# A change to a kernel

A Trainium2 kernel in raw Bass. Each change is traced through the code before it is run; then its result is given, and at the end why.

## The inputs

From the reference program:

~~~python
D_MODEL = 2048
BATCH = 1
SEQ = 256
DEPTH = 2
DEC_BATCH = 8
DEC_SEQ = 1
PAST_LEN = 2048
PAGE_SIZE = 128
RW_HD = 64
RW_W = D_MODEL // 4
RW_HEADS = RW_W // RW_HD
RW_LORA_W = 64
RW_LORA_A = 64
RW_LORA_V = 32
RW_LORA_G = 128
RW_P = 3 * RW_W + RW_LORA_W + RW_LORA_A + RW_LORA_G
RW_GN_EPS = 64e-5
RET_V = 128
RET_QK = 64
RET_W = 3 * D_MODEL // 8
RET_HEADS = RET_W // RET_V
RET_P = 2 * RET_HEADS * RET_QK + 2 * RET_W
ML_V = 128
ML_QK = 64
ML_W = D_MODEL - RW_W - RET_W
ML_HEADS = ML_W // ML_V
ML_P = 2 * ML_HEADS * ML_QK + 2 * ML_W + 2 * ML_HEADS
ML_GATE_CAP = 15.0
MIX_W = RW_W + RET_W + ML_W
P_TOTAL = RW_P + RET_P + ML_P
D_FF = ((8 * D_MODEL + 3 * 256 - 1) // (3 * 256)) * 256
CHUNK = 128
ROPE_BASE = 10000.0
LN_EPS = 1e-5
NORM_EPS = 1e-6
ALPHA = (2 * DEPTH) ** 0.25
BETA = (8 * DEPTH) ** -0.25
kernel_name = 'hymba_rwkv7_retnet_mlstm_step'
~~~

The reference program's inputs, by name, type and shape:

~~~text
x_prompt: float32 [1, 256, 2048]
x_sample: float32 [8, 1, 2048]
state_rw_shift: float32 [2, 8, 2048]
state_rw_wkv: float32 [2, 8, 8, 64, 64]
state_ret: float32 [2, 8, 6, 64, 128]
state_ml_c: float32 [2, 8, 6, 64, 128]
state_ml_n: float32 [2, 8, 6, 64]
state_ml_m: float32 [2, 8, 6]
ln0_g: float32 [2048]
ln0_b: float32 [2048]
w_in: float32 [2, 2048, 6412]
rw_mu: float32 [2, 1792]
rw_w0: float32 [2, 512]
rw_w2: float32 [2, 64, 512]
rw_a0: float32 [2, 512]
rw_a2: float32 [2, 64, 512]
rw_g2: float32 [2, 128, 512]
rw_kk: float32 [2, 512]
rw_ka: float32 [2, 512]
rw_rk: float32 [2, 512]
rw_lnx_g: float32 [2, 512]
rw_lnx_b: float32 [2, 512]
rw_v0: float32 [1, 512]
rw_v1: float32 [1, 2048, 32]
rw_vmu: float32 [1, 32]
rw_v2: float32 [1, 32, 512]
ml_ib: float32 [2, 6]
ml_fb: float32 [2, 6]
ml_norm: float32 [2, 768]
w_out: float32 [2, 2048, 2048]
ln1_g: float32 [2, 2048]
ln1_b: float32 [2, 2048]
w_gate: float32 [2, 2048, 5632]
w_up: float32 [2, 2048, 5632]
w_down: float32 [2, 5632, 2048]
ln2_g: float32 [2, 2048]
ln2_b: float32 [2, 2048]
~~~

## The kernel

This version passes the check below. Parts that the changes do not touch are left out, as marked.

~~~python
import numpy as np
import concourse.bass as bass
from concourse import mybir
F32 = mybir.dt.float32
F32R = mybir.dt.float32r
ALU = mybir.AluOpType
ACT = mybir.ActivationFunctionType
AX = mybir.AxisListType
D = 2048
SEQ, NS = 256, 8
T = SEQ + NS
TW = T + NS
DEPTH = 2
KB = D // 128
CH = 128
NCH = SEQ // CH
RW_W, RW_HEADS, RW_HD = 512, 8, 64
RW_BLK = RW_W // 128
RW_P = 3 * RW_W + 64 + 64 + 128
RW_PB = RW_P // 128
AH, AP_, AV = 6, 3, 128
P_TOTAL = 6412
PAST = 2048
D_FF = 5632
FB = D_FF // 128
# ... lines 26 to 29 left out
GC = 512
RING = 4
PRM = [('rw_mu', RW_PB), ('rw_w0', 4), ('rw_a0', 4), ('rw_kk', 4), ('rw_ka', 4), ('rw_rk', 4), ('rw_lnx_g', 4),
       ('rw_lnx_b', 4), ('ml_norm', AH), ('ln1_g', KB), ('ln1_b', KB), ('ln2_g', KB), ('ln2_b', KB), ('rw_v0', 4)]
PRM_AT, _n = {}, 0
for _name, _rows in PRM:
    PRM_AT[_name] = _n
    _n += _rows
PRM_ROWS = _n
TAIL_SLABS = KB // 2
GROUP_SLABS = KB // 2
IN_GROUPS = 12
DOWN_SLABS = FB // 2
FF_GROUPS = D_FF // GC
# ... lines 44 to 46 left out
def constants():
    f = np.float32
    p, q = np.arange(128)[:, None], np.arange(128)[None, :]
    ident = (p == q)
# ... lines 51 to 56 left out
    first = ((p // 2 == q // 2) & (p < q))
# ... lines 58 to 89 left out
def build(nc, a, o):
    mm, tr = nc.tensor.matmul, nc.tensor.transpose
# ... lines 92 to 98 left out
    xh = put("x_hi", [128, KB, TW], F32R)
    xl = put("x_lo", [128, KB, TW], F32R)
# ... lines 101 to 104 left out
    prm2 = put("params", [128, 2, 128])
# ... lines 106 to 117 left out
    ident, halves, swap, ones = (base[:, i, :] for i in range(4))
    arena = here[0]
    def at(name, off, shape, dt=F32):
        assert arena + off + int(np.prod(shape[1:])) * 4 <= nc.sbuf_usable_end, name
        return nc.alloc_sbuf_tensor_at(name, shape, dt, offset=arena + off)
    BLK, BLW = T * 4, TW * 4
    O_H, O_L = 0, KB * BLK
    P_RET = 2 * KB * BLK
    P_MX = P_RET + 18 * BLW
    P_RAW = P_MX + 22 * BLK
# ... lines 128 to 149 left out
    def little(name, shape, dt=F32):
        t = at(name, small[0], shape, dt)
        small[0] += -(-int(np.prod(shape[1:])) * 4 // 32) * 32
        return t
# ... lines 154 to 160 stand in the diff
    ka1 = little("one_minus_ka", [128, 4])
    amid = little("rw_amid", [128, 4, NCH])
    namid = little("rw_namid", [128, 4, NCH])
    eamid = little("rw_eamid", [128, 4, NCH])
    wsam = little("rw_wsam", [128, 4, NS])
    enam = little("rw_enamid", [128, 4, NCH])
    eend = little("rw_eend", [128, 4, NCH])
# ... lines 168 to 173 stand in the diff
    zst = at("rw_state", P_RAW + 8192 + 6144, [128, 4, 64])
    tm = at("rw_t", P_T + 8 * BLK, [128, RW_HEADS, CH])
    ym = at("rw_tT", P_T + 8 * BLK + 4096, [128, RW_HEADS, CH])
# ... lines 177 to 181 left out
    usb = at("rw_u", O_H + 14592, [128, RW_W])
    yt = at("rw_y", O_L + 4352, [128, 4, T])
    lora = at("rw_lora", O_L + 8576, [128, 3, RW_W])
# ... lines 185 to 191 stand in the diff
    qs = at("a_qs", B0 + 3168, [128, AP_, T])
    ktok = at("a_ktok", B0 + 6336, [128, NCH, AP_ * 128])
    vtok = at("a_vtok", B0 + 9408, [128, NCH, AH * 128])
    ssb = at("a_scores", B0 + 15552, [128, 2, AH, CH])
    st = at("a_state", B0 + 21696, [128, 2, AP_, 128])
# ... lines 197 to 199 left out
    sq = at("a_squares", B0, [128, AH, T])
    assert B0 + 34176 <= P_END
# ... lines 202 to 208 stand in the diff
    kst = at("a_k_turned", B0 + 15552 + 1024, [AH * NS, AP_, 128])
    vst = at("a_v_streams", B0 + 6336, [AH * NS, NS, 128])
    msam = at("m_sample", P_RET, [128, AP_, NS, 128])
    rows = at("m_rows", B0 + 27840, [AH, 6, T])
    mnq = at("m_nq", P_RET + 12288 + 4 * BLK, [128, AP_, CH])
    mnt = at("m_ntmp", B0 + 26880, [128, AP_])
    mnc = at("m_ncols", B0 + 26912, [128, 2, AP_])
    mct = at("m_ct", B0 + 26944, [128, NCH, AH])
    msn = at("m_nsample", B0 + 27008, [128, AP_, NS])
# ... lines 218 to 222 left out
    ps = nc.alloc_psum_tensor("psum", [128, 8, 512], F32)
# ... lines 224 to 229 left out
    S = Names()
# ... lines 231 to 241 left out
    def col(l, name, i):
        return prm2[:, l % 2, PRM_AT[name] + i:PRM_AT[name] + i + 1]
# ... lines 244 to 261 left out
    def slab0(l, part):
        n = l * LAYER_SLABS
        for name, slabs in (('tail', TAIL_SLABS), ('in', IN_GROUPS * 8), ('out', 32), ('up', 16 * FF_GROUPS),
                            ('down', 4 * DOWN_SLABS)):
            if name == part:
                return n
            n += slabs
    def group0(l, part):
        n = 1 + l * LAYER_GROUPS
        for name, groups in (('tail', 1), ('in', IN_GROUPS), ('out', 8), ('up', 2 * FF_GROUPS), ('down', 4)):
            if name == part:
                return n
            n += groups
# ... lines 275 to 293 left out
    OUT_A = 20
# ... lines 295 to 297 left out
    class Parts:
        def __init__(self, plan_, one):
            self.i, self.one, self.goals, before = 0, one, {}, 0
            slabs = plan_['end'] // 8
# ... lines 302 to 311 left out
        def to(self, name):
            self.goal = self.goals[name]
            while self.i < self.goal:
                self.step()
            following = self.names.index(name) + 1
            if following < len(self.names):
                self.goal = self.goals[self.names[following]]
    block = nc.Block()
    with block:
        @block.sync
        def _(sp):
# ... lines 323 to 326 left out
            def load(s, j, src, k0, c0):
                free(s)
                sp.dma_start(raw[:, j % RING, :, :], src[:, k0:k0 + 2, ds(c0, GC)]).then_inc(raw_loaded[j % RING], 16)
            sp.wait_ge(S.raw_cleared, 1)
            sp.wait_ge(S.start_loaded, 48)
            for l in range(DEPTH):
                win = a['w_in'][l].rearrange("(k p) n -> p k n", p=128)
                c0 = IN_GROUPS * GC
                for j in range(TAIL_SLABS):
# ... lines 336 to 338 left out
                    sp.dma_start(rj[:, :, 0:262], win[:, 2 * j:2 * j + 2, c0:c0 + 262]).then_inc(raw_loaded[j % RING], 16)
                    sp.dma_start(rj[:, :, 288:294], win[:, 2 * j:2 * j + 2, c0 + 262:c0 + 268]).then_inc(tail_loaded[j % RING], 16)
# ... lines 341 to 365 stand in the diff
            sp.wait_ge(S.y_rows, 3)
            sp.dma_start(o['y_sample'][:, 0, :], y_tok[0:NS, 2, :]).then_inc(S.y_stored, 16)
            sp.wait_ge(S.y_stored, 48)
            sp.wait_ge(S.shift_stored, 32 * DEPTH)
            sp.wait_ge(S.rw_stored, 16 * 5 * DEPTH)
            sp.wait_ge(S.ret_stored, 16 * 4 * DEPTH)
            sp.wait_ge(S.ml_stored, 16 * 10 * DEPTH)
        @block.tensor
        def _(pe):
            def product(s, j, g, k0, last_k, bh, bl, nt, blocks=4, ready=None, setat=None):
                pe.wait_ge(S.lo_ready, s + 1)
                if k0 == 0 and g is not None:
                    pe.wait_ge(S.evacuated, g - 1)
                if setat is None:
                    setat = 4 * ((j // ((last_k + 1) // 2)) % 2)
                if ready is not None:
                    pe.wait_ge(S.x_ready, ready + (k0 // 4 + 2 if k0 else 1))
                for k in (k0, k0 + 1):
                    for n in range(blocks):
                        w0 = wh[:, j % RING, k - k0, 128 * n:128 * n + 128]
                        w1 = wl[:, j % RING, k - k0, 128 * n:128 * n + 128]
                        out = ps[:, setat + n, 0:nt]
                        mm(out, w1, bh[:, k, 0:nt], start=(k == 0), stop=False)
                        mm(out, w0, bl[:, k, 0:nt], start=False, stop=False)
                        last = mm(out, w0, bh[:, k, 0:nt], start=False, stop=(k == last_k))
                last.then_inc(S.slab_used, 1)
            def groups(s0, g0, bodies, kblocks, bh, bl, nt, ready=None, hidden=None):
                slabs = kblocks // 2
                with pe.Fori(0, bodies) as it:
                    for j in range(2 * slabs):
                        if hidden and j == slabs - 2:
                            pe.wait_ge(S.hidden_ready, hidden)
                        product(it * (2 * slabs) + (s0 + j), j, it * 2 + (g0 + j // slabs), 2 * (j % slabs),
                                kblocks - 1, bh, bl, nt, ready=ready if j < slabs else None)
# ... lines 400 to 411 left out
            class Behind:
# ... lines 413 to 415 left out
                def to(self, name):
                    while self.i < self.plan[name]:
                        k = self.i % self.kblocks
                        if k == 0:
                            pe.wait_ge(S.evacuated, self.g0 + self.i // self.kblocks)
                        if self.i == 4 and self.done:
                            pe.wait_ge(S.a_done, self.done)
                        kblock(self.s0 + self.i // 2, self.i % 2, k, 0, *self.b, 0, self.kblocks - 1)
                        self.i += 1
            def to_rows(src, n, w, bank0, sem):
# ... lines 426 to 442 stand in the diff
                        last = mm(ps[:, 1, 0:T], ones, SQ[:, b, :], start=(b == 0), stop=(b == KB - 1))
                last.then_inc(S.ln_sumsq_all, 1)
            pe.wait_ge(S.x_loaded, 48)
            for q in range(4):
# ... lines 447 to 450 left out
                for b in range(4):
                    bank = ps[:, 4 * (q % 2) + b]
# ... lines 453 to 455 left out
                    last = tr(bank[:, SEQ:T], x_tok[0:NS, 2, f:f + 128], ident[0:NS, 0:NS])
                last.then_inc(S.x_turned, 1)
# ... lines 458 to 464 stand in the diff
                kT = (lambda p: src[:, AP_ + p, :])
                vT = (lambda h: src[:, 2 * AP_ + h, :])
# ... lines 467 to 480 left out
                for c in range(NCH):
                    for h in range(AH):
                        r = slice(64 * (h % 2), 64 * (h % 2) + 64)
                        bank, hc = hb(h, 4 + 2 * c, 128)
# ... lines 485 to 487 left out
                for c in range(NCH):
# ... lines 489 to 493 left out
                    for h in range(AH):
                        r = slice(64 * (h % 2), 64 * (h % 2) + 64)
                        bank, hc = hb(h, 4, 128)
# ... lines 497 to 559 left out
            for l in range(DEPTH):
# ... lines 561 to 603 left out
                for c in range(NCH):
# ... lines 605 to 614 left out
                    for q in range(2):
# ... lines 616 to 618 left out
                        for what, lhs0 in ((0, 18), (1, 4)):
                            if q:
                                pe.wait_ge(S.rw_pairs_taken, 4 * n + 1 + what)
                            for e in range(4):
                                h = 4 * q + e
                                r = slice(64 * (h % 2), 64 * (h % 2) + 64)
                                bank = 4 + 2 * what + e % 2
# ... lines 626 to 633 left out
                    for h in range(RW_HEADS):
                        r = slice(64 * (h % 2), 64 * (h % 2) + 64)
                        bank, hc = hb(h, 4, 128)
# ... lines 637 to 663 left out
                    for h in range(RW_HEADS):
                        r = slice(64 * (h % 2), 64 * (h % 2) + 64)
                        hc = slice(64 * h, 64 * h + 64)
                        bank, oc = hb(h, 6, 64)
# ... lines 668 to 761 left out
                pe.wait_ge(S.a_done, 2 * l + 2)
                for g in range(4):
                    s = slab0(l, 'out') + OUT_A + 3 * g
                    if g:
# ... lines 766 to 773 stand in the diff
            pe.wait_ge(S.x_ready, 10 * DEPTH + 5)
            to_rows(lambda b: R[:, b, 0:128], KB, 128, 0, S.y_turned)
# ... lines 776 to 779 left out
        def _(act):
            own = Own(act, S.act_steps)
            A = nc.scalar.activation
            def hi4(s0, pieces=None):
                for j in range(RING):
                    act.wait_ge(raw_loaded[j], s0 * 4 + 16)
# ... lines 786 to 790 left out
            def his(s0, n):
                with act.Fori(0, n // RING) as it:
                    hi4(it * RING + s0)
# ... lines 794 to 797 left out
            def behind(l, first, dst, d0, plan_):
                base_ = slab0(l, 'in') + 8 * first
                def one(i):
                    if i % 8 == 7:
# ... lines 802 to 807 stand in the diff
                return Parts(plan_, one)
            def tail_pieces(l, turn):
# ... lines 810 to 812 left out
            act.dma_start(x_tok[:, 0:2, 0:D // 2], xp[:, :, 0:D // 2]).then_inc(S.x_loaded, 16)
            act.dma_start(x_tok[0:NS, 2, :], a['x_sample'][:, 0, :]).then_inc(S.x_loaded, 16)
            act.dma_start(x_tok[:, 0:2, D // 2:D], xp[:, :, D // 2:D]).then_inc(S.start_loaded, 16)
# ... lines 816 to 825 left out
            def norm_parts(n, gam_, bet_, last=False, ahead=None):
                for q in range(4):
                    qs_, Rq = slice(4 * q, 4 * q + 4), quarter(n, q)
                    act.wait_ge(S.ln_centered, 4 * n + q + 1)
                    A(SQ[:, qs_, :], Rq, ACT.Square).then_inc(S.ln_squared, 1)
                act.wait_ge(S.ln_sumsq_all, n + 1)
                A(ln_m[:, :], ps[:, 1, 0:T], ACT.Sqrt, bias=eps[:, 0:1], scale=1.0 / D).then_inc(S.ln_std, 1)
                for i, (b0, b1) in enumerate(PIECES):
                    act.wait_ge(S.ln_scaled, 5 * n + i + 1)
                    Rp = piece(n, i)
                    for b in range(b1 - b0):
                        ins = A(Rp[:, b, :], Rp[:, b, :], ACT.Identity, scale=gam_(b0 + b), bias=bet_(b0 + b))
                    if last:
                        ins.then_inc(S.x_ready, 1)
                    else:
                        own(ins)
                        A(xh[:, b0:b1, 0:T], Rp, ACT.Copy).then_inc(S.x_hi_ready, 1)
# ... lines 843 to 865 stand in the diff
                    act.wait_ge(S.a_turned, 2 * n + c + 1)
                    A(ktok[:, c, :], ps[:, 4, 0:384], ACT.Copy)
# ... lines 868 to 895 left out
                a0 = 10 if ml else 4
# ... lines 897 to 903 stand in the diff
            hi4(0, tail_pieces(0, 0))
            norm_parts(0, lambda b: prm0[:, b:b + 1], lambda b: prm0[:, 16 + b:17 + b], ahead=0)
# ... lines 906 to 918 stand in the diff
                A(mx[0:64, 12, :], mx[0:64, 12, :], ACT.Tanh)
# ... lines 920 to 961 left out
                for c in range(NCH):
# ... lines 963 to 984 left out
                    bg.to(f'u{c}')
# ... lines 986 to 1005 stand in the diff
                act.wait_ge(S.rw_gn_sum, 2 * l + 2)
                A(ln_s[0:RW_HEADS, :], ps[0:RW_HEADS, 4, 0:T], ACT.Sqrt, bias=eps[0:RW_HEADS, 2:3],
                  scale=1.0 / RW_HD).then_inc(S.rw_gn_std, 1)
                bg.to('gnsp')
# ... lines 1010 to 1039 stand in the diff
                own(A(rows[:, 0, :], rows[:, 0, :], ACT.Tanh, bias=mlb2[:, 0:1], scale=1.0 / CAP))
                own(A(rows[:, 1, :], rows[:, 1, :], ACT.Tanh, bias=mlb2[:, 1:2], scale=1.0 / CAP))
                own(A(rows[:, 1, :], rows[:, 1, :], ACT.Sigmoid, scale=CAP))
                A(rows[:, 1, :], rows[:, 1, :], ACT.Ln).then_inc(S.m_logf, 1)
# ... lines 1044 to 1048 left out
                A(men[:, :], rows[:, 2, :], ACT.Exp, scale=-1.0).then_inc(S.m_rows_e, 1)
                act.wait_ge(S.m_exp_in, l + 1)
                for h in range(AH):
                    for c in range(NCH):
# ... lines 1053 to 1072 stand in the diff
                    hi4(s + 4)
                    act.wait_ge(S.slab_used, s + 4)
                    act.wait_ge(S.gated, it + (l * FF_GROUPS + 1))
# ... lines 1076 to 1081 left out
                norm_parts(2 * l + 2, lambda b: col(l, 'ln2_g', b), lambda b: col(l, 'ln2_b', b), last=l + 1 == DEPTH,
                           ahead=l + 1 if l + 1 < DEPTH else None)
# ... lines 1084 to 1089 left out
        def _(dve):
# ... lines 1091 to 1099 left out
            def lo4(s0, slots=range(RING)):
                for j in slots:
                    dve.wait_ge(S.hi_ready, s0 + (j + 1))
                    TT(wl[:, j, :, :], raw[:, j, :, :], wh[:, j, :, :].bitcast(F32), ALU.subtract).then_inc(S.lo_ready, 1)
            def evacuate(used, what):
                dve.wait_ge(S.slab_used, used)
                what().then_inc(S.evacuated, 1)
            def lo1(s):
                dve.wait_ge(S.hi_ready, s + 1)
                TT(wl[:, s % RING, :, :], raw[:, s % RING, :, :], wh[:, s % RING, :, :].bitcast(F32),
                   ALU.subtract).then_inc(S.lo_ready, 1)
            def out_part(l, i):
                s0, g0 = slab0(l, 'out'), group0(l, 'out')
# ... lines 1113 to 1118 stand in the diff
                    dve.wait_ge(S.evacuated, g0 + q + 1)
                    own(STT(R1[q][:, :, :], xl[:, qs_, 0:T].bitcast(F32), ALPHA, R1[q][:, :, :], ALU.mult, ALU.add))
                if i >= OUT_A and (i - OUT_A) % 3 == 2:
                    q = (i - OUT_A) // 3
                    dve.wait_ge(S.slab_used, s0 + i + 1)
                    b0 = 4 * ((q + 1) % 2)
                    TT(R1[q][:, :, :], R1[q][:, :, :], ps[:, b0:b0 + 4, 0:T], ALU.add).then_inc(S.evacuated, 1)
                    dve.wait_ge(S.evacuated, g0 + 4 + q + 1)
# ... lines 1127 to 1133 left out
            def residual_x(blk, count):
                Rb = R[:, ds(blk, 4), :]
                TS(Rb, xh[:, ds(blk, 4), 0:T].bitcast(F32), ALPHA, None, ALU.mult).then_inc(S.resid_part, 1)
                dve.wait_ge(S.resid_part, count * 2 + 1)
                STT(Rb, xl[:, ds(blk, 4), 0:T].bitcast(F32), ALPHA, Rb, ALU.mult, ALU.add).then_inc(S.resid_part, 1)
                dve.wait_ge(S.resid_part, count * 2 + 2)
            def residual_group(used, blk, set_, count, g):
                Rb = R[:, ds(blk, 4), :]
                dve.wait_ge(S.slab_used, used)
                TT(Rb, Rb, ps[:, set_:set_ + 4, 0:T], ALU.add).then_inc(S.evacuated, 1)
# ... lines 1144 to 1150 stand in the diff
                for q in range(4):
                    Rq = quarter(n, q)
# ... lines 1153 to 1165 stand in the diff
                def scale(i):
                    Rp = piece(n, i)
                    TT(Rp, Rp, each(ln_m[:, :], Rp.shape[1]), ALU.mult).then_inc(S.ln_scaled, 1)
                def low(i):
                    b0, b1 = PIECES[i]
                    dve.wait_ge(S.x_hi_ready, 5 * n + i + 1)
                    TT(xl[:, b0:b1, 0:T], piece(n, i), xh[:, b0:b1, 0:T].bitcast(F32), ALU.subtract).then_inc(S.x_ready, 1)
                for i in range(3):
                    scale(i)
                for i in range(5):
                    if not last:
                        low(i)
                    if i < 2:
                        scale(i + 3)
                    if ahead is not None and i == 3:
                        lo1(ahead)
                        lo1(ahead + 1)
            def attention(l, ml, n, bg):
                def then(ins):
                    own(ins)
                    bg.step()
                src = pml if ml else pret
# ... lines 1188 to 1270 left out
                TT(ol[:, a0:a0 + AH, :], ay[:, :, :], oh[:, a0:a0 + AH, :].bitcast(F32), ALU.subtract).then_inc(S.a_done, 1)
# ... lines 1272 to 1279 left out
                    own(TT(gu[:, :, :], gu[:, :, :], R[:, 8:12, :], ALU.add))
            dve.wait_ge(S.x_taken_odd, 2)
# ... lines 1282 to 1288 stand in the diff
                dve.wait_ge(S.layer_taken, l + 1)
                own(TS(ka1[:, :], cols(l, 'rw_ka', 4), -1.0, 1.0, ALU.mult, ALU.add))
# ... lines 1291 to 1293 left out
                def mix(g, i):
                    b0, n = 4 * g, min(4, RW_PB - 4 * g)
                    pr, m = praw[:, b0:b0 + n, :], mx[:, b0:b0 + n, :]
# ... lines 1297 to 1474 left out
                TT(rtmp[:, 0:4, :], ps[:, 4:8, 0:T], each(rrot[:, 1, :], 4), ALU.mult).then_inc(S.ret_swap_taken, 1)
# ... lines 1476 to 1482 left out
                for dst, b0, t0 in ((qs, 0, AH), (kw, AP_, AH + AP_)):
                    for c in range(NCH):
                        cs = slice(CH * c, CH * c + CH)
# ... lines 1486 to 1492 stand in the diff
                dve.wait_ge(S.mlb_loaded, 32 * (l + 1))
                own(TS(mlb2[:, :], mlb[:, :], 1.0 / CAP, None, ALU.mult))
                own(v.tensor_copy(rows[:, 0, :], ptail[0:AH, 2, 0:T]))
                v.tensor_copy(rows[:, 1, :], ptail[32:32 + AH, 2, 0:T]).then_inc(S.m_gates_in, 1)
# ... lines 1497 to 1502 left out
                STT(rows[:, 0, :], rows[:, 0, :], CAP, rows[:, 2, :], ALU.mult, ALU.subtract).then_inc(S.m_rows_c, 1)
                bg.to('rows')
# ... lines 1505 to 1510 stand in the diff
                    if c + 1 < NCH:
                        then(TT(mcol[:, :], rows[:, 2, CH * c + CH - 1:CH * c + CH], rows[:, 3, CH * c + CH - 1:CH * c + CH], ALU.add))
                        then(v.tensor_copy(rows[:, 4, CH * c + CH:CH * c + 2 * CH], mcol[:, :].to_broadcast([AH, CH])))
                TT(rows[:, 3, SEQ:T], rows[:, 0, SEQ:T], rows[:, 4, SEQ:T], ALU.max).then_inc(S.m_rows_m, 1)
# ... lines 1515 to 1540 left out
                TT(mnq[:, :, :], qs[:, :, CH:SEQ], over(mnc[:, 0, :], CH), ALU.mult).then_inc(S.m_nq, 1)
                then(TT(mnt[:, :], mnc[:, 0, :], mdc[:, :], ALU.mult))
                then(TT(mnc[:, 1, :], mnc[:, 1, :], mnt[:, :], ALU.add))
                attention(l, True, 2 * l + 1, bg)
# ... lines 1545 to 1551 stand in the diff
                    s = it * 16 + slab0(l, 'up')
                    lo4(s + 4)
                    lo4(s + 8)
                    dve.wait_ge(S.gate_sig, it + (l * FF_GROUPS + 1))
                    TT(gu[:, :, :], sg[:, :, :], ps[:, 0:4, 0:T], ALU.mult).then_inc(S.evacuated, 1)
                    dve.wait_ge(S.evacuated, it * 2 + (group0(l, 'up') + 1))
                    dve.sem_inc(S.gated, 1)
                    lo4(s + 12)
                    lo4(s + 16)
                    dve.wait_ge(S.slab_used, s + 16)
                    TT(gu[:, :, :], gu[:, :, :], ps[:, 4:8, 0:T], ALU.mult).then_inc(S.evacuated, 1)
                    dve.wait_ge(S.evacuated, it * 2 + (group0(l, 'up') + 2))
                    v.tensor_copy(hh[:, ds(it * 4, 4), :], gu[:, :, :]).then_inc(S.hidden_hi, 1)
                    dve.wait_ge(S.hidden_hi, it + (l * FF_GROUPS + 1))
                    TT(hl[:, ds(it * 4, 4), :], gu[:, :, :], hh[:, ds(it * 4, 4), :].bitcast(F32), ALU.subtract).then_inc(S.hidden_ready, 1)
                def down(s, blk, before, g, more):
                    for k in range(4, 24, 4):
                        lo4(s + k)
                    residual_x(blk, before)
                    residual_group(s + DOWN_SLABS, blk, 0, before, g + 1)
# ... lines 1572 to 1578 left out
                        lo4(s + 44, (3,))
                g = group0(l, 'down')
# ... lines 1581 to 1586 stand in the diff
                    down(slab0(l, 'down'), 0, 4 * l, g, True)
                    down(slab0(l, 'down') + 2 * DOWN_SLABS, 8, 4 * l + 2, g + 2, False)
# ... lines 1589 to 1613 left out
~~~

## The check

Each version is built for the chip and then run in the instruction-level simulator with its race detector on. The run must end, and the outputs must be finite and agree with the reference within bounds. A version can fail by a data race, a semaphore race, a deadlock, NaN or inf, wrong values, a read of memory that it has not written, or a refusal by the build. The simulator fills memory that was never written with NaN and refuses most reads of bytes that still belong to an earlier tile.

## Change 1, to the kernel above

~~~diff
--- before.py
+++ after.py
@@ -154,7 +154,7 @@
     ln_s = little("ln_sum", [128, T])
     ln_m = little("ln_stat", [128, T])
     ptail = little("p_tail", [128, 3, TW])
-    prm_tok = at("params_rows", (2 * FB + KB) * BLK, [PRM_ROWS, 128])
+    prm_rows = [at("params_rows_first", (2 * FB + KB) * BLK, [PRM_ROWS, 128]), at("params_rows_next", 2 * FB * BLK, [PRM_ROWS, 128])]
     prm0_tok = at("params0_rows", (2 * FB + KB) * BLK + 512, [32, 128])
     mlb = little("ml_bias", [AH, 2])
     vmu = little("v_mu", [96, 1])
@@ -168,6 +168,7 @@
     mlb2 = little("ml_bias_scaled", [AH, 2])
     mfin = little("m_final", [AH, NS + 1])
     mcol = little("m_carried", [AH, 1])
+    mst = little("m_state", [AH, NS])
     rows9 = at("shift_cols", P_RET + 16384, [128, KB, 1 + NS])
     mq = at("rw_mq", P_RAW, [128, RW_HEADS, 2, CH])
     tok = at("rw_tok", P_RAW + 8192, [128, 3, RW_W])
@@ -185,7 +186,7 @@
     srw = at("rw_sample", O_L + 8576, [128, 4, NS, 64])
     s1t = at("rw_sample_t1", P_RAW, [128, 4, NS, 64])
     s2t = at("rw_sample_t2", P_T + 8 * BLK, [128, 4, NS, 64])
-    shift_tok = at("shift_rows", P_RET, [NS, D])
+    shift_toks = [at("shift_rows_first", P_RET, [NS, D]), at("shift_rows_next", 2 * FB * BLK + 512, [NS, D])]
     shift_out = at("shift_out", P_RET + 8192, [1 + NS, D])
     B0 = P_MX + 16 * BLW + 12 * BLK
     kw = at("a_kw", B0, [128, AP_, T])
@@ -202,7 +203,7 @@
     rtmp = at("r_tmp", B0 + 6336, [128, AH, T])
     rsam = at("r_sample", P_MX + 16 * BLW, [128, AP_, NS, 128])
     rdec = at("r_decays", O_H + 10 * BLK, [128, 12, 128])
-    rrot = at("r_rotary", O_L + 10 * BLK, [128, 2, T])
+    rrot = at("r_rotary", O_H + 4352, [128, 2, T])
     mgate = at("m_gate", B0 + 6336, [128, AH, T])
     pml = at("p_ml", P_MX, [128, 16, TW])
     kvs = at("a_kv_sample", B0 + 15552, [128, AP_ + 1, AH * NS])
@@ -341,25 +342,99 @@
                     if l:
                         v1 = a['rw_v1'][l - 1].rearrange("(k p) n -> p k n", p=128)
                         sp.dma_start(rj[:, :, 320:352], v1[:, 2 * j:2 * j + 2, :]).then_inc(tail_loaded[j % RING], 16)
-                def stream(src, s0, bodies, kblocks):
-                    slabs = kblocks // 2
-                    with sp.Fori(0, bodies) as it:
-                        for j in range(2 * slabs):
-                            load(it * (2 * slabs) + (s0 + j), j, src, 2 * (j % slabs), it * (2 * GC) + GC * (j // slabs))
-                stream(win, slab0(l, 'in'), IN_GROUPS // 2, KB)
+                heads = lambda t: t.rearrange("b (p e) k v -> p (e k) b v", e=2)
+                rwi, rwo = heads(a['state_rw_wkv'][l]), heads(o['s_wkv'][l])
+                rei, reo = heads(a['state_ret'][l]), heads(o['s_ret'][l])
+                mli, mlo = heads(a['state_ml_c'][l]), heads(o['s_mlc'][l])
+                mni, mno = (t.rearrange("b (p e) k -> p (e k) b", e=2) for t in (a['state_ml_n'][l], o['s_mln'][l]))
+                for i in range(8 * IN_GROUPS):
+                    s = slab0(l, 'in') + i
+                    load(s, s, win, 2 * (i % 8), GC * (i // 8))
+                    if i == 2:
+                        sp.wait_ge(S.x_ready, 10 * l + 5)
+                        sp.dma_start(lora[0:64, 0, :], a['rw_w2'][l]).then_inc(S.lora_loaded, 16)
+                        sp.dma_start(lora[64:128, 0, :], a['rw_a2'][l]).then_inc(S.lora_loaded, 16)
+                    if i == 3:
+                        sp.dma_start(lora[:, 1, :], a['rw_g2'][l]).then_inc(S.lora_loaded, 16)
+                    if i == 4 and l:
+                        sp.dma_start(lora[64:96, 2, :], a['rw_v2'][l - 1]).then_inc(S.lora_loaded, 16)
+                        sp.dma_start(vmu[64:96, :], a['rw_vmu'][l - 1].rearrange("(h a) -> h a", a=1)).then_inc(S.lora_loaded, 16)
+                    if i == 5:
+                        sp.dma_start(mlb[:, 0:1], a['ml_ib'][l].rearrange("(h a) -> h a", a=1)).then_inc(S.mlb_loaded, 16)
+                        sp.dma_start(mlb[:, 1:2], a['ml_fb'][l].rearrange("(h a) -> h a", a=1)).then_inc(S.mlb_loaded, 16)
+                    if i == 6:
+                        sp.dma_start(mst[:, :], a['state_ml_m'][l].rearrange("b h -> h b"), allow_slow_non_contiguous=True).then_inc(S.m_m_loaded, 16)
+                    if i == 40:
+                        sp.wait_ge(S.shift_rows, l + 1)
+                        sp.dma_start(o['p_shift'][l], shift_out[0:1, :]).then_inc(S.shift_stored, 16)
+                        sp.dma_start(o['s_shift'][l], shift_out[1:1 + NS, :]).then_inc(S.shift_stored, 16)
+                    if 48 <= i < 52:
+                        sp.wait_ge(S.rw_g, l + 1)
+                        if l:
+                            sp.wait_ge(S.rw_v, l)
+                        sp.dma_start(srw[:, i - 48, :, :], rwi[i - 48]).then_inc(S.rw_sample_loaded, 16)
+                    if i == 63:
+                        sp.wait_ge(S.rw_y, NCH * (l + 1))
+                        sp.dma_start(rrot[:, :, :].rearrange("p a b -> p (a b)"), a['c_rot']).then_inc(S.rdec_loaded, 16)
+                        sp.dma_start(rdec[:, :, :].rearrange("p a b -> p (a b)"), a['c_ret']).then_inc(S.rdec_loaded, 16)
+                    if i == 66:
+                        sp.wait_ge(S.rw_chunk_done, NCH * (l + 1))
+                        sp.dma_start(o['p_wkv'][l, 0].rearrange("(p e) k v -> (e k) p v", e=2), zst[:, :, :]).then_inc(S.rw_stored, 16)
+                        sp.wait_ge(S.rw_sample_new, l + 1)
+                    if 66 <= i < 70:
+                        sp.dma_start(rwo[i - 66], srw[:, i - 66, :, :]).then_inc(S.rw_stored, 16)
+                    if 70 <= i < 73:
+                        sp.dma_start(rsam[:, i - 70, :, :], rei[i - 70]).then_inc(S.a_sample_loaded, 16)
+                    if 74 <= i < 77:
+                        sp.dma_start(msn[:, i - 74, :], mni[i - 74], allow_slow_non_contiguous=True).then_inc(S.m_n_loaded, 16)
+                    if i == 92:
+                        sp.wait_ge(S.a_state_kept, 4 * l + 2)
+                        sp.dma_start(o['p_ret'][l, 0].rearrange("(p e) k v -> (e k) p v", e=2), st[:, 1, :, :]).then_inc(S.ret_stored, 16)
+                        sp.wait_ge(S.a_pair_done, 2 * AP_ * l + AP_)
+                    if i >= 93:
+                        sp.dma_start(reo[i - 93], rsam[:, i - 93, :, :]).then_inc(S.ret_stored, 16)
                 wo = a['w_out'][l].rearrange("(k p) n -> p k n", p=128)
                 s = slab0(l, 'out')
                 for first, last in ((0, 5), (5, 8)):
                     for g in range(4):
                         for j in range(first, last):
                             load(s, s, wo, 2 * j, g * GC)
+                            i = s - slab0(l, 'out')
+                            if i == 0:
+                                sp.wait_ge(S.a_sample_y, 2 * l + 1)
+                            if i < AP_:
+                                sp.dma_start(msam[:, i, :, :], mli[i]).then_inc(S.a_sample_loaded, 16)
+                            if i == 28:
+                                sp.wait_ge(S.a_done, 2 * l + 2)
+                                sp.dma_start(o['p_mlc'][l, 0].rearrange("(p e) k v -> (e k) p v", e=2), st[:, 1, :, :]).then_inc(S.ml_stored, 16)
+                            if i > 28:
+                                sp.dma_start(mlo[i - 29], msam[:, i - 29, :, :]).then_inc(S.ml_stored, 16)
                             s += 1
                 wg = a['w_gate'][l].rearrange("(k p) n -> p k n", p=128)
                 wu = a['w_up'][l].rearrange("(k p) n -> p k n", p=128)
-                with sp.Fori(0, FF_GROUPS) as it:
+                for j in range(16):
+                    load(slab0(l, 'up') + j, j, wg if j < 8 else wu, 2 * (j % 8), 0)
+                    if j < AP_:
+                        sp.dma_start(mno[j], msn[:, j, :], allow_slow_non_contiguous=True).then_inc(S.ml_stored, 16)
+                    if j == 3:
+                        sp.dma_start(o['p_mln'][l, 0].rearrange("(p e) k -> (e k) p", e=2), mnc[:, 1, :], allow_slow_non_contiguous=True).then_inc(S.ml_stored, 16)
+                        sp.dma_start(o['p_mlm'][l, 0].rearrange("(h a) -> h a", a=1), mfin[:, NS:NS + 1]).then_inc(S.ml_stored, 16)
+                        sp.dma_start(o['s_mlm'][l].rearrange("b h -> h b"), mfin[:, 0:NS], allow_slow_non_contiguous=True).then_inc(S.ml_stored, 16)
+                    if l + 1 < DEPTH and j == 8:
+                        sp.wait_ge(S.ml_stored, 160 * (l + 1))
+                        sp.dma_start(shift_toks[1][:, :], a['state_rw_shift'][l + 1]).then_inc(S.shift_loaded, 16)
+                    if l + 1 < DEPTH and j > 8:
+                        for name, n in PRM[2 * (j - 9):2 * (j - 8)]:
+                            src = a[name][l if name == 'rw_v0' else l + 1].rearrange("(b c) -> b c", c=128)
+                            sp.dma_start(prm_rows[1][PRM_AT[name]:PRM_AT[name] + n, :], src).then_inc(S.prm_loaded, 16)
+                with sp.Fori(1, FF_GROUPS) as it:
                     for j in range(16):
                         load(it * 16 + (slab0(l, 'up') + j), j, wg if j < 8 else wu, 2 * (j % 8), it * GC)
-                stream(a['w_down'][l].rearrange("(k p) n -> p k n", p=128), slab0(l, 'down'), 2, FB)
+                wd = a['w_down'][l].rearrange("(k p) n -> p k n", p=128)
+                with sp.Fori(0, 2) as it:
+                    for j in range(2 * DOWN_SLABS):
+                        load(it * (2 * DOWN_SLABS) + (slab0(l, 'down') + j), j, wd, 2 * (j % DOWN_SLABS),
+                             it * (2 * GC) + GC * (j // DOWN_SLABS))
             for t in range(2):
                 sp.wait_ge(S.y_rows, t + 1)
                 sp.dma_start(o['y_prompt'][0, 128 * t:128 * t + 128, :], y_tok[:, t, :]).then_inc(S.y_stored, 16)
@@ -426,17 +501,20 @@
                 for b in range(n):
                     last = tr(ps[0:w, bank0 + b // 4, 128 * (b % 4):128 * (b % 4) + 128], src(b), ident)
                 last.then_inc(sem, 1)
-            def norm_sums(n, nxt=None):
+            def turn_layer(l, bank, c0):
+                pe.wait_ge(S.prm_loaded, 16 * (13 * (l + 1) + l))
+                pr = PRM_ROWS if l else PRM_ROWS - 4
+                tr(ps[:, bank, c0:c0 + pr], prm_rows[l][0:pr, :], ident[0:pr, 0:pr])
+                pe.wait_ge(S.shift_loaded, 16 * (l + 1))
+                for b in range(KB):
+                    last = tr(ps[:, bank + 1, c0 + 8 * b:c0 + 8 * b + 8], shift_toks[l][:, 128 * b:128 * b + 128],
+                              ident[0:NS, 0:NS])
+                last.then_inc(S.layer_turned, 1)
+            def norm_sums(n, first=False):
                 pe.wait_ge(S.ln_sum, n + 1)
                 mm(ps[:, 0, 0:T], ones, ln_s[:, :], start=True, stop=True).then_inc(S.ln_sum_all, 1)
-                if nxt is not None:
-                    pe.wait_ge(S.prm_loaded, 16 * (13 * (nxt + 1) + nxt))
-                    pr = PRM_ROWS if nxt else PRM_ROWS - 4
-                    tr(ps[:, 2, 0:pr], prm_tok[0:pr, :], ident[0:pr, 0:pr])
-                    pe.wait_ge(S.shift_loaded, 16 * (nxt + 1))
-                    for b in range(KB):
-                        last = tr(ps[:, 3, 8 * b:8 * b + 8], shift_tok[:, 128 * b:128 * b + 128], ident[0:NS, 0:NS])
-                    last.then_inc(S.layer_turned, 1)
+                if first:
+                    turn_layer(0, 2, 0)
                 for q in range(4):
                     pe.wait_ge(S.ln_squared, 4 * n + q + 1)
                     for b in range(4 * q, 4 * q + 4):
@@ -458,7 +536,7 @@
             pe.wait_ge(S.tables_loaded, 16 * 5)
             pe.wait_ge(S.x_taken_odd, 2)
             tr(ps[:, 4, 0:32], prm0_tok[:, :], ident[0:32, 0:32]).then_inc(S.prm0_turned, 1)
-            norm_sums(0, 0)
+            norm_sums(0, True)
             def attention(l, ml, n, bg):
                 src = pml if ml else pret
                 qT = (lambda p: src[:, p, :])
@@ -766,8 +844,10 @@
                         pe.wait_ge(S.evacuated, group0(l, 'out') + 3 + g)
                     for i in range(6):
                         kblock(s + i // 2, i % 2, 10 + i, 4 * ((g + 1) % 2), oh, ol, 10, KB - 1)
-                norm_sums(2 * l + 1, l + 1 if l + 1 < DEPTH else None)
+                norm_sums(2 * l + 1)
                 groups(slab0(l, 'up'), group0(l, 'up'), FF_GROUPS, KB, xh, xl, T, ready=10 * l + 5)
+                if l + 1 < DEPTH:
+                    turn_layer(l + 1, 0, TW)
                 pe.wait_ge(S.hidden_ready, FF_GROUPS * (l + 1) - 1)
                 groups(slab0(l, 'down'), group0(l, 'down'), 2, FB, hh, hl, T, hidden=FF_GROUPS * (l + 1))
                 norm_sums(2 * l + 2)
@@ -802,6 +882,8 @@
                         act.wait_ge(S.slab_used, base_ + i + 1)
                         if first == 4 and i == 7:
                             act.wait_ge(S.shift_stored, 32 * (l + 1))
+                        if first == 8 and i == 7:
+                            act.wait_ge(S.rw_done, l + 1)
                         b = 4 * (i // 8) + d0
                         A(dst[:, b:b + 4, 0:T], ps[:, 0:4, 0:T], ACT.Copy).then_inc(S.evacuated, 1)
                     hi1(base_ + RING + i)
@@ -843,23 +925,6 @@
                     if ahead is not None and i == 3:
                         hi_tail(ahead, RING)
                         hi_tail(ahead, RING + 1)
-            def early_loads(l):
-                for name, n in PRM:
-                    if name == 'rw_v0' and l == 0:
-                        continue
-                    src = a[name][l - 1 if name == 'rw_v0' else l].rearrange("(b c) -> b c", c=128)
-                    act.dma_start(prm_tok[PRM_AT[name]:PRM_AT[name] + n, :], src).then_inc(S.prm_loaded, 16)
-                act.dma_start(shift_tok[:, :], a['state_rw_shift'][l]).then_inc(S.shift_loaded, 16)
-            def layer_loads(l):
-                act.wait_ge(S.x_ready, 10 * l + 5)
-                act.dma_start(mlb[:, 0:1], a['ml_ib'][l].rearrange("(h a) -> h a", a=1)).then_inc(S.mlb_loaded, 16)
-                act.dma_start(mlb[:, 1:2], a['ml_fb'][l].rearrange("(h a) -> h a", a=1)).then_inc(S.mlb_loaded, 16)
-                act.dma_start(lora[0:64, 0, :], a['rw_w2'][l]).then_inc(S.lora_loaded, 16)
-                act.dma_start(lora[64:128, 0, :], a['rw_a2'][l]).then_inc(S.lora_loaded, 16)
-                act.dma_start(lora[:, 1, :], a['rw_g2'][l]).then_inc(S.lora_loaded, 16)
-                if l:
-                    act.dma_start(lora[64:96, 2, :], a['rw_v2'][l - 1]).then_inc(S.lora_loaded, 16)
-                    act.dma_start(vmu[64:96, :], a['rw_vmu'][l - 1].rearrange("(h a) -> h a", a=1)).then_inc(S.lora_loaded, 16)
             def attention(l, ml, n, bg):
                 for c in range(NCH):
                     bg.to(f'turn{c}')
@@ -897,7 +962,10 @@
                 act.wait_ge(S.a_out, n + 1)
                 A(oh[:, a0:a0 + AH, :], ay[:, :, :], ACT.Copy).then_inc(S.a_out_hi, 1)
                 bg.to('end')
-            early_loads(0)
+            for name, n in PRM[:-1]:
+                src = a[name][0].rearrange("(b c) -> b c", c=128)
+                act.dma_start(prm_rows[0][PRM_AT[name]:PRM_AT[name] + n, :], src).then_inc(S.prm_loaded, 16)
+            act.dma_start(shift_toks[0][:, :], a['state_rw_shift'][0]).then_inc(S.shift_loaded, 16)
             for q in (1, 3):
                 act.wait_ge(S.x_turned, q + 1)
                 A(R[:, 4 * q:4 * q + 4, :], ps[:, 4:8, 0:T], ACT.Copy).then_inc(S.x_taken_odd, 1)
@@ -906,13 +974,9 @@
             for l in range(DEPTH):
                 hi_tail(l, RING + 2)
                 hi_tail(l, RING + 3)
-                layer_loads(l)
                 his(slab0(l, 'in'), 36)
                 act.wait_ge(S.shift_turned, l + 1)
                 A(shift_out[:, :].rearrange("p (a b) -> p a b", a=4), ps[0:1 + NS, 4:8, :], ACT.Copy).then_inc(S.shift_rows, 1)
-                act.wait_ge(S.shift_rows, l + 1)
-                act.dma_start(o['p_shift'][l], shift_out[0:1, :]).then_inc(S.shift_stored, 16)
-                act.dma_start(o['s_shift'][l], shift_out[1:1 + NS, :]).then_inc(S.shift_stored, 16)
                 bg = behind(l, 4, pret, 2, rw_plan)
                 bg.to('in')
                 act.wait_ge(S.rw_mix, l + 1)
@@ -986,20 +1050,7 @@
                     act.wait_ge(S.rw_u, n + 1)
                     A(usb[:, :], ps[:, 4, :], ACT.Copy, scale=-1.0).then_inc(S.rw_u_kept, 1)
                     bg.to(f'out{c}')
-                    if c == 0:
-                        si = a['state_rw_wkv'][l].rearrange("b (p e) k v -> p (e k) b v", e=2)
-                        so = o['s_wkv'][l].rearrange("b (p e) k v -> p (e k) b v", e=2)
-                        for p in range(4):
-                            act.dma_start(srw[:, p, :, :], si[p]).then_inc(S.rw_sample_loaded, 16)
-                bg.to('sa')
-                act.wait_ge(S.rw_chunk_done, NCH * (l + 1))
-                act.dma_start(o['p_wkv'][l, 0].rearrange("(p e) k v -> (e k) p v", e=2), zst[:, :, :]).then_inc(S.rw_stored, 16)
-                for name in ('sv', 'sy'):
-                    bg.to(name)
-                act.wait_ge(S.rw_sample_new, l + 1)
-                for p in range(4):
-                    act.dma_start(so[p], srw[:, p, :, :]).then_inc(S.rw_stored, 16)
-                for name in ('gn', 'gnss'):
+                for name in ('sa', 'sv', 'sy', 'gn', 'gnss'):
                     bg.to(name)
                 act.wait_ge(S.rw_gn_c, l + 1)
                 A(tmp[:, :, :], yt[:, :, :], ACT.Square).then_inc(S.rw_gn_in, 1)
@@ -1010,30 +1061,11 @@
                 act.wait_ge(S.rw_out, l + 1)
                 A(oh[:, 0:4, :], yt[:, :, :], ACT.Copy).then_inc(S.rw_out_hi, 1)
                 bg.to('end')
-                act.wait_ge(S.rw_done, l + 1)
-                act.wait_ge(S.rw_stored, 80 * (l + 1))
-                act.dma_start(rdec[:, :, :].rearrange("p a b -> p (a b)"), a['c_ret']).then_inc(S.rdec_loaded, 16)
-                act.dma_start(rrot[:, :, :].rearrange("p a b -> p (a b)"), a['c_rot']).then_inc(S.rdec_loaded, 16)
-                si = a['state_ret'][l].rearrange("b (p e) k v -> p (e k) b v", e=2)
-                so = o['s_ret'][l].rearrange("b (p e) k v -> p (e k) b v", e=2)
-                for p in range(AP_):
-                    act.dma_start(rsam[:, p, :, :], si[p]).then_inc(S.a_sample_loaded, 16)
                 bg = behind(l, 8, pml, 0, ret_plan)
                 for name in ('swap', 'swap1', 'turn0'):
                     bg.to(name)
+                act.wait_ge(S.rw_stored, 80 * (l + 1))
                 attention(l, False, 2 * l, bg)
-                act.dma_start(o['p_ret'][l, 0].rearrange("(p e) k v -> (e k) p v", e=2), st[:, 1, :, :]).then_inc(S.ret_stored, 16)
-                for p in range(AP_):
-                    act.dma_start(so[p], rsam[:, p, :, :]).then_inc(S.ret_stored, 16)
-                act.wait_ge(S.a_done, 2 * l + 1)
-                si = a['state_ml_c'][l].rearrange("b (p e) k v -> p (e k) b v", e=2)
-                so = o['s_mlc'][l].rearrange("b (p e) k v -> p (e k) b v", e=2)
-                ni = a['state_ml_n'][l].rearrange("b (p e) k -> p (e k) b", e=2)
-                no = o['s_mln'][l].rearrange("b (p e) k -> p (e k) b", e=2)
-                for p in range(AP_):
-                    act.dma_start(msam[:, p, :, :], si[p]).then_inc(S.a_sample_loaded, 16)
-                    act.dma_start(msn[:, p, :], ni[p], allow_slow_non_contiguous=True).then_inc(S.m_n_loaded, 16)
-                act.dma_start(rows[:, 4, SEQ:T], a['state_ml_m'][l].rearrange("b h -> h b"), allow_slow_non_contiguous=True).then_inc(S.m_m_loaded, 16)
                 bg = Parts(ml_plan, lambda i: hi1(slab0(l, 'out') + RING + i))
                 bg.to('rows')
                 act.wait_ge(S.m_gates_in, l + 1)
@@ -1053,20 +1085,9 @@
                         last = A(ssb[:, c, h, :], ssb[:, c, h, :], ACT.Exp, bias=mct[:, c, h:h + 1])
                 last.then_inc(S.m_exp, 1)
                 attention(l, True, 2 * l + 1, bg)
-                act.dma_start(o['p_mlc'][l, 0].rearrange("(p e) k v -> (e k) p v", e=2), st[:, 1, :, :]).then_inc(S.ml_stored, 16)
-                act.dma_start(o['p_mln'][l, 0].rearrange("(p e) k -> (e k) p", e=2), mnc[:, 1, :], allow_slow_non_contiguous=True).then_inc(S.ml_stored, 16)
-                act.dma_start(o['p_mlm'][l, 0].rearrange("(h a) -> h a", a=1), mfin[:, NS:NS + 1]).then_inc(S.ml_stored, 16)
-                act.dma_start(o['s_mlm'][l].rearrange("b h -> h b"), mfin[:, 0:NS], allow_slow_non_contiguous=True).then_inc(S.ml_stored, 16)
-                for p in range(AP_):
-                    act.dma_start(so[p], msam[:, p, :, :]).then_inc(S.ml_stored, 16)
-                    act.dma_start(no[p], msn[:, p, :], allow_slow_non_contiguous=True).then_inc(S.ml_stored, 16)
-                his(slab0(l, 'out') + OUT_A + 4, 4)
-                act.wait_ge(S.a_done, 2 * l + 2)
+                his(slab0(l, 'out') + OUT_A + 4, 12)
+                norm_parts(2 * l + 1, lambda b: col(l, 'ln1_g', b), lambda b: col(l, 'ln1_b', b))
                 act.wait_ge(S.ml_stored, 160 * (l + 1))
-                if l + 1 < DEPTH:
-                    early_loads(l + 1)
-                his(slab0(l, 'out') + OUT_A + 8, 8)
-                norm_parts(2 * l + 1, lambda b: col(l, 'ln1_g', b), lambda b: col(l, 'ln1_b', b))
                 with act.Fori(0, FF_GROUPS) as it:
                     s = it * 16 + (slab0(l, 'up') + 4)
                     hi4(s)
@@ -1113,6 +1134,8 @@
                 if i < OUT_A and i % 5 == 4:
                     q = i // 5
                     dve.wait_ge(S.slab_used, s0 + i + 1)
+                    if q == 1:
+                        dve.wait_ge(S.ret_stored, 64 * (l + 1))
                     qs_ = slice(4 * q, 4 * q + 4)
                     STT(R1[q][:, :, :], xh[:, qs_, 0:T].bitcast(F32), ALPHA, ps[:, 0:4, 0:T],
                         ALU.mult, ALU.add).then_inc(S.evacuated, 1)
@@ -1144,7 +1167,14 @@
                 dve.wait_ge(S.evacuated, g)
                 TT(gu[:, :, :], gu[:, :, :], R[:, ds(blk, 4), :], ALU.add).then_inc(S.resid_sum, 1)
                 dve.wait_ge(S.resid_sum, count + 1)
-            def norm(n, nxt=None, last=False, first=None, ahead=None):
+            def take_layer(l, bank, c0):
+                dve.wait_ge(S.layer_turned, l + 1)
+                npr = PRM_ROWS if l else PRM_ROWS - 4
+                own(v.tensor_copy(prm2[:, l % 2, 0:npr], ps[:, bank, c0:c0 + npr]))
+                sh = ps[:, bank + 1, c0:c0 + 128].rearrange("p (b s) -> p b s", s=NS)
+                own(v.tensor_copy(xh[:, :, T:TW], sh))
+                TT(xl[:, :, T:TW], sh, xh[:, :, T:TW].bitcast(F32), ALU.subtract).then_inc(S.layer_taken, 1)
+            def norm(n, last=False, first=None, ahead=None):
                 v.tensor_reduce(ln_s[:, :], gu[:, :, :].rearrange("p b t -> p t b"), AX.X, ALU.add).then_inc(S.ln_sum, 1)
                 dve.wait_ge(S.ln_sum_all, n + 1)
                 own(TS(ln_m[:, :], ps[:, 0, 0:T], 1.0 / D, None, ALU.mult))
@@ -1153,13 +1183,8 @@
                     TT(Rq, Rq, each(ln_m[:, :], 4), ALU.subtract).then_inc(S.ln_centered, 1)
                 if first is not None:
                     lo4(first)
-                if nxt is not None:
-                    dve.wait_ge(S.layer_turned, nxt + 1)
-                    npr = PRM_ROWS if nxt else PRM_ROWS - 4
-                    own(v.tensor_copy(prm2[:, nxt % 2, 0:npr], ps[:, 2, 0:npr]))
-                    sh = ps[:, 3, 0:128].rearrange("p (b s) -> p b s", s=NS)
-                    own(v.tensor_copy(xh[:, :, T:TW], sh))
-                    TT(xl[:, :, T:TW], sh, xh[:, :, T:TW].bitcast(F32), ALU.subtract).then_inc(S.layer_taken, 1)
+                if n == 0:
+                    take_layer(0, 2, 0)
                 dve.wait_ge(S.ln_std, n + 1)
                 own(v.reciprocal(ln_m[:, :], ln_m[:, :]))
                 dve.wait_ge(S.ln_centered, 4 * n + 4)
@@ -1282,7 +1307,7 @@
             own(TT(gu[:, :, :], gu[:, :, :], R[:, 12:16, :], ALU.add))
             dve.wait_ge(S.prm0_turned, 1)
             own(v.tensor_copy(prm0[:, :], ps[:, 4, 0:32]))
-            norm(0, 0, first=0, ahead=RING)
+            norm(0, first=0, ahead=RING)
             for l in range(DEPTH):
                 dve.wait_ge(S.x_ready, 10 * l + 5)
                 TT(rows9[:, :, :], xh[:, :, SEQ - 1:T].bitcast(F32), xl[:, :, SEQ - 1:T].bitcast(F32), ALU.add).then_inc(S.shift_cols, 1)
@@ -1486,7 +1511,6 @@
                         last = TT(dst[:, :, cs], pret[:, b0:b0 + AP_, cs], rdec[:, t0:t0 + AP_, :], ALU.mult)
                 last.then_inc(S.a_prepared, 1)
                 attention(l, False, 2 * l, bg)
-                dve.wait_ge(S.ret_stored, 64 * (l + 1))
                 dve.wait_ge(S.evacuated, group0(l, 'in') + 12)
                 bg = Parts(ml_plan, lambda i: out_part(l, i))
                 then = (lambda ins: (own(ins), bg.step()))
@@ -1505,6 +1529,7 @@
                 dve.wait_ge(S.m_rows_c, l + 1)
                 dve.wait_ge(S.m_m_loaded, 16 * (l + 1))
                 then(v.memset(rows[:, 4, 0:CH], 0.0))
+                then(v.tensor_copy(rows[:, 4, SEQ:T], mst[:, :]))
                 for c in range(NCH):
                     cs = slice(CH * c, CH * c + CH)
                     then(v.tensor_tensor_scan(rows[:, 3, cs], rows[:, 0, cs], rows[:, 0, cs], mcol[:, :] if c else 0.0, ALU.max, ALU.max))
@@ -1545,7 +1570,7 @@
                 dve.wait_ge(S.a_done, 2 * l + 2)
                 for i in range(OUT_A, 32):
                     out_part(l, i)
-                norm(2 * l + 1, l + 1 if l + 1 < DEPTH else None)
+                norm(2 * l + 1)
                 dve.wait_ge(S.x_ready, 10 * l + 10)
                 dve.wait_ge(S.ml_stored, 160 * (l + 1))
                 with dve.Fori(0, FF_GROUPS) as it:
@@ -1581,6 +1606,8 @@
                 dve.wait_ge(S.hidden_ready, FF_GROUPS * (l + 1))
                 own(v.memset(gu[:, :, :], 0.0))
                 if l + 1 < DEPTH:
+                    take_layer(l + 1, 0, TW)
+                if l + 1 < DEPTH:
                     with dve.Fori(0, 2) as it:
                         down(it * (2 * DOWN_SLABS) + slab0(l, 'down'), it * 8, it * 2 + 4 * l, it * 2 + g, True)
                 else:
~~~

### Trace

1. Hunks in order.
- `prm_tok` becomes `prm_rows[0]` and `prm_rows[1]`; the second sits at `2 * FB * BLK`.
- A new little tile `mst` is added, 32 bytes per partition.
- `shift_tok` becomes `shift_toks`; the second starts at `2 * FB * BLK + 512`.
- `rrot` moves to `O_H + 4352`.
- The sync queue takes over most per-layer loads and stores, placed between slab loads.
- PE gets `turn_layer`. Layer 0 uses banks 2 and 3; layer 1 uses banks 0 and 1 from column TW, between the up and down groups.
- ACT loses its DMAs and gains waits on `rw_done`, `rw_stored` and `ml_stored`.
- DVE gets `take_layer`, a copy from `mst`, and a later `ret_stored` wait.

2. Parameter count. `PRM` has 14 entries. Layer 0 loads `PRM[:-1]`, 13 DMAs. In layer 0's up phase, j = 9 to 15 takes `PRM[0:2]` to `PRM[12:14]`, 14 more. `turn_layer(1)` waits `16 * (13 * 2 + 1)`, which is 27 DMAs, and 13 + 14 = 27. For `rw_v0` the index `l` equals the old `l - 1` of the next layer. The counts agree.

3. Store counts. `ret_stored`: one at i = 92 and three at 93 to 95, so 64 per layer. `rw_stored`: one plus four, 80. `ml_stored`: out 28, then 29 to 31, then three `mno`, then three at j = 3, so 10 DMAs and 160. Every wait constant matches.

4. Does SP wait on something that needs its own later loads? At i = 40 it waits `shift_rows`. ACT signals that after `his(slab0(l, 'in'), 36)`, which needs slabs 0 to 35 only, already issued. At i = 2 the `x_ready` wait comes after all tail loads, and the norm uses tail slabs only. At i = 48 and i = 63 the answer depends on `rw_plan`, whose lines are left out. No cycle shows in print.

5. New name `mst`. It is loaded at i = 6 and counted by `m_m_loaded`. DVE has `dve.wait_ge(S.m_m_loaded, 16 * (l + 1))` before `v.tensor_copy(rows[:, 4, SEQ:T], mst[:, :])`. Both operands are in SBUF on AH partitions, so the copy is legal and ordered.

6. `rrot` bytes. BLK is 1056, so it covers O_H + 4352 to 6464. Retention's `oh[:, 4:10]` spans 4224 to 10560 and is written at that attention's end, after the rotary reads. RWKV's `oh[:, 0:4]` ends at 4224. RWKV tiles in the left-out lines 177 to 181 cannot be placed.

7. `prm_rows[1]` lies at 92928, which is B0 + 9472, inside the mLSTM tiles (B0 is 83456). SP waits `S.ml_stored` at j = 8 before writing there. Load up + 8 also reuses the raw slot of up + 4, whose low half DVE makes after the norm. What else sits there during up is left out.

8. PSUM columns of `turn_layer(1, 0, TW)`. `PRM_ROWS` is 14 + 28 + 6 + 64 + 4 = 116. Bank 0 gets columns 272 to 388, and bank 1 gets 272 to 400. Both fit in 512, and neither touches the byte range 0:T used by the products.

9. Are banks 0 and 1 idle when PE transposes into them? The last up body has its gate group in banks 0 to 3, read by `TT(gu[:, :, :], sg[:, :, :], ps[:, 0:4, 0:T], ALU.mult)`. The up group after it waits only for `evacuated` at g - 1, which does not cover that read. But DVE issues `lo4(s + 12)` only after waiting for that evacuation, and PE's `product` on slab s + 12 waits `pe.wait_ge(S.lo_ready, s + 1)`. So PE cannot finish the up groups before the gate read is complete. ACT's sigmoid read comes before `gate_sig`, on which DVE waited. This side is ordered.

10. Next, the other side: when does DVE read the transposed layer, and what may PE write meanwhile? `take_layer(l + 1, 0, TW)` waits `layer_turned`, then runs `own(v.tensor_copy(prm2[:, l % 2, 0:npr], ps[:, bank, c0:c0 + npr]))` on bank 0 and two reads of bank 1. It ends by incrementing `layer_taken`. It stands after `dve.wait_ge(S.hidden_ready, FF_GROUPS * (l + 1))` and the `gu` memset.

11. PE after `turn_layer` for l = 0. It waits `pe.wait_ge(S.hidden_ready, FF_GROUPS * (l + 1) - 1)`, value 10, met one trip before DVE finishes. Then `groups(slab0(l, 'down'), ...)` starts with j = 0 and `setat` 0. Its waits:
- `lo_ready` for down slab 0: `lo4(s + 16)` in the last up trip (it = 10) makes down slabs 0 to 3, ahead of the last evacuation.
- `evacuated` at g - 1: group0('down') - 1 equals `it*2 + group0('up') + 1` for it = 10, the last gate evacuation, already done by step 9.
- `ready` is None, and `hidden` is waited for only at j = 20.

No wait on `layer_taken` appears here.

12. By hand, PE then runs slabs down 0 to 3, 4 x 2 x 4 x 3 = 96 matmuls, writing `ps[:, 0..3, 0:T]`. Meanwhile DVE waits `slab_used` for the last up slab, evacuates banks 4 to 7, makes `hh` and `hl`, clears `gu`, and then reads banks 0 and 1. PE is held only at slab 4, whose low half comes in `down()`, after `take_layer`. So the reads and the first 96 matmuls are unordered and fall in the same stretch of time.

13. Do disjoint columns excuse it? The Trainium skill's PSUM page says a TensorE write and a VectorE read on one bank and 32-partition quadrant collide even at disjoint columns, and that nothing arbitrates. All 128 partitions are involved. The `start` flag clears bits, not data, so the transposed values survive, but the collision remains. The layer 0 turn used banks 2 and 3, with bank 1 sums beside it, and the in-projection came behind the `layer_taken` chain, so it had no such overlap.

14. Remaining places. `ACT` now waits for `ml_stored` after `norm_parts`, so its `SQ` writes may run beside the `msn` and `mnc` stores; the address of `SQ` is left out. `ret_stored` is now awaited at `q == 1`; the address of `R1[0]` is left out too. The `msam` loads rest on `a_sample_y`, whose increment is not printed.

15. Weighing. The counts and new names close. The fault that the printed lines show is the unguarded bank sharing between the first down products and `take_layer`, met at the end of layer 0. It needs the detector to judge by bank rather than by byte, which the question's race class includes. A deadlock from the unseen plans or a race on `SQ` is possible but not shown. The forecast is a data race, a PSUM bank conflict on bank 0 or 1.

Verdict before the run: it fails with a data race (chance of passing: 27 in 100).

### Result

The version failed with a data race.

~~~text
PsumBankConflict: PSUM bank conflict (core 0): DVE READ(psum) and the earlier PE WRITE(psum) both use PSUM bank 0, partitions 0-31, and nothing orders them: the earlier instruction is PE instruction #8536 and engine DVE is only synchronized with PE instructions through #8473.
Prior Instruction I-7035 :  PE Matmult out=[dt.float32@psum_set:[[4096, 128], [1, 264]]] in=[dt.float32r@h_hi_75_set+1320:[[11616, 128], [1, 264]], dt.float32r@w_hi_52_set+2560:[[4096, 128], [1, 128]]] start_tensor_calc=False stop_tensor_calc=False tile_size=(128, 128) tile_position=(0, 0) 
Current Instruction I-16696 : DVE TensorCopy wait:S[layer_turned]>=2 out=[dt.float32@params_55_set+128:[[256, 128], [1, 116]]] in=[dt.float32@psum_set+272:[[4096, 128], [1, 116]]]  update:S[dve_steps]++1
~~~

## Trying a fix

Steps 11 to 13 found this: PE #8536 is 63 past #8473, so down slab 2, block 5, is already in bank 0 when `take_layer` reads it. `layer_taken` also covers bank 1 and keeps the turn where change 1 put it; PE must wait for 2.

~~~diff
--- before.py
+++ after.py
@@ -849,4 +849,5 @@
                 if l + 1 < DEPTH:
                     turn_layer(l + 1, 0, TW)
+                    pe.wait_ge(S.layer_taken, l + 2)
                 pe.wait_ge(S.hidden_ready, FF_GROUPS * (l + 1) - 1)
                 groups(slab0(l, 'down'), group0(l, 'down'), 2, FB, hh, hl, T, hidden=FF_GROUPS * (l + 1))
~~~

`take_layer` increments `layer_taken` to 2 after its last reads of banks 0 and 1, so every down product comes behind them. DVE reaches that point with only the up products and the turn, both issued before the new wait, so no cycle is visible. The remaining risk is a fault in layer 1 that this one hid, where the loads moved to SP meet left-out tiles; layer 0 already ran nearly to its end. Chance of passing: 83 in 100.

The patched version passed the check.

The pass confirms the cause: the wait follows `take_layer`'s last bank reads, and this cures the fault on the simulator; the patched version was not run on a chip. It gives up the overlap of layer 0's first 96 down matmuls with DVE's work before those reads, but keeps the moved loads and the turn. "Layer 0 already ran nearly to its end" is false: the run stopped at the third of 88 down slabs.

## Why change 1 failed

The deciding rule, in the message and the Trainium skill's PSUM page, is conflict by bank and quadrant. The page says that colliding reads mostly get wrong data, so on a chip the values read could be wrong if the two overlap; not run. In the kernel before the change, the layer 1 read preceded `low`, whose `x_ready` held the up products.

The trace in hindsight. The forecast was right, and by the real cause. Steps 10 to 12 decided it, by setting PE's waits against the place of the DVE reads; step 13 supplied the rule. The reported matmul is among the 96 that step 12 counts.

Step 1's "ACT loses its DMAs" is too wide: ACT still issues the loads of `x_tok` and of layer 0's parameter and shift rows. Its "gains waits" is wrong too: ACT already waited on `rw_done`, `rw_stored` and `ml_stored`, and the diff moves those waits. Step 15's "met at the end of layer 0" is wrong as well: the overlap comes at the start of that layer's down products. None of these touches the forecast. Step 13's "`layer_taken` chain" for the layer 0 in-projection rests on left-out lines, as do the doubts of steps 4, 6, 7 and 14.

Those doubts lie in lines that the patched version keeps, so its pass shows no deadlock from the sync waits and no detected race on `SQ`, `R1` or the moved tiles. No second fault showed.

To carry over. When a PSUM read is moved, check that waits order it against every access that another engine makes to the same bank and quadrant, either before or after; free columns in the same bank do not protect it.
